# A change to a kernel

A Trainium2 kernel in Tile for eight cores. Each change is traced through the code before it is run; then its result is given, and at the end why.

## The inputs

From the reference program:

~~~python
D_MODEL = 2048
BATCH = 1
SEQ = 256
DEPTH = 1
HEAD_DIM = 128
N_MIX_HEADS = D_MODEL // HEAD_DIM
N_HEADS_A = 4
N_HEADS_B = 6
N_HEADS_C = 6
DILATED_PATTERNS = ((128, 1), (512, 4), (2048, 16))
C_HEADS_PER_PATTERN = N_HEADS_C // len(DILATED_PATTERNS)
OUT_WIDTH = (N_HEADS_A + N_HEADS_B + C_HEADS_PER_PATTERN) * HEAD_DIM
MOBA_BLOCK = 256
MOBA_TOPK = 3
MOBA_Q_CHUNK = 64
SB_Q_BLOCK = 128
ROPE_THETA = 10000.0
MEM_LEN = 256
CROSS_HEADS = 4
CROSS_HEAD_DIM = 128
D_FF = 4 * D_MODEL
RMS_EPS = 1e-6
NEG_INF = -1e30
kernel_name = "hybrid_moba_stickbreak_dilated_block"
_drawn_inputs = setup_float32
def setup_float32(seed: int = 0) -> dict:
    key = jax.random.key(0)
    ks = jax.random.split(key, 17)
    f32 = jnp.float32
    def nrm(k, shape, scale):
        return jax.random.normal(k, shape, f32) * scale
    def gain(k, shape):
        return 1.0 + 0.02 * jax.random.normal(k, shape, f32)
    cw = CROSS_HEADS * CROSS_HEAD_DIM
    return {
        "x": nrm(ks[0], (BATCH, SEQ, D_MODEL), 1.0),
        "mem": nrm(ks[1], (BATCH, MEM_LEN, D_MODEL), 1.0),
        "g_mix": gain(ks[2], (DEPTH, D_MODEL)),
        "w_in": nrm(ks[3], (DEPTH, D_MODEL, 3 * N_MIX_HEADS * HEAD_DIM), D_MODEL ** -0.5),
        "g_out_a": gain(ks[4], (DEPTH, N_HEADS_A * HEAD_DIM)),
        "g_out_b": gain(ks[5], (DEPTH, N_HEADS_B * HEAD_DIM)),
        "g_out_c": gain(ks[6], (DEPTH, C_HEADS_PER_PATTERN * HEAD_DIM)),
        "w_out": nrm(ks[7], (DEPTH, OUT_WIDTH, D_MODEL), OUT_WIDTH ** -0.5),
        "g_cross": gain(ks[8], (DEPTH, D_MODEL)),
        "g_mem": gain(ks[9], (D_MODEL,)),
        "w_cq": nrm(ks[10], (DEPTH, D_MODEL, cw), D_MODEL ** -0.5),
        "w_ckv": nrm(ks[11], (DEPTH, D_MODEL, 2 * cw), D_MODEL ** -0.5),
        "w_co": nrm(ks[12], (DEPTH, cw, D_MODEL), cw ** -0.5),
        "g_mlp": gain(ks[13], (DEPTH, D_MODEL)),
        "w_up": nrm(ks[14], (DEPTH, D_MODEL, D_FF), D_MODEL ** -0.5),
        "w_down": nrm(ks[15], (DEPTH, D_FF, D_MODEL), D_FF ** -0.5),
        "g_final": gain(ks[16], (D_MODEL,)),
    }
def setup_float32(seed=0):
    import zlib
    import numpy as np
    out = dict(_drawn_inputs(seed))
    spreads = {}
    factors = {'g_out_a': 6.711,
     'g_out_b': 5.355,
     'g_out_c': 8.0,
     'g_cross': 8.0,
     'g_mem': 8.0,
     'g_mlp': 10.331,
     'g_final': 8.506}
    for name, (base, spread) in spreads.items():
        noise = np.random.default_rng([zlib.crc32(name.encode()), seed]).standard_normal(out[name].shape)
        drawn = base * np.exp(spread * noise) if base else spread * noise
        out[name] = __import__('jax').numpy.asarray(drawn.astype(out[name].dtype))
    for name, factor in factors.items():
        out[name] = (out[name] * factor).astype(out[name].dtype)
    return out
def setup_inputs():
    return {k: jnp.asarray(v).astype(jnp.bfloat16) for k, v in setup_float32(0).items()}
~~~

## The kernel

This version passes the check below. Parts that the changes do not touch are left out, as marked.

~~~python
import numpy as np
import ml_dtypes
from concourse import mybir
import concourse.bass as bass
BF = mybir.dt.bfloat16
F32 = mybir.dt.float32
HF = mybir.dt.float16
U16 = mybir.dt.uint16
AF = mybir.ActivationFunctionType
ALU = mybir.AluOpType
AX = mybir.AxisListType
G8 = [list(range(8))]
ALLC = ("core_a", "core_b", "hbm")
NEG = -1.0e30
EPS = 1e-6
def input_shard_spec():
    return {
        "w_out": (None, None, ALLC),
        "w_cq": (None, ALLC, None),
        "w_ckv": (None, None, ("core_a", "core_b")),
        "mem": (None, "hbm", None),
        "w_co": (None, None, ALLC),
# ... lines 23 to 28 left out
def _tables():
# ... lines 30 to 33 left out
    trig = np.zeros((8, 128, 512), np.float32)
    flags = np.zeros((8, 128, 4), np.float32)
    tab = np.zeros((8, 128, 1024), np.float32)
    q = np.arange(256)[:, None]
    k = np.arange(256)[None, :]
    d = q - k
    for c in range(8):
        isA, isB, isC = c < 2, 2 <= c < 5, c >= 5
        if isB:
            trig[c, :, 0:256] = 1.0
            ok = d > 0
        else:
            trig[c, :, 0:256] = cos
            trig[c, :, 256:512] = sin
            ok = d >= 0
            if c == 5:
# ... lines 50 to 52 left out
            if c == 7:
                ok = ok & (d % 16 == 0)
        m = np.where(ok, 0.0, NEG).astype(np.float32)
        mt = m.T
        tab[c, :, 0:256] = mt[0:128, :]
        tab[c, :, 256:384] = mt[128:256, 128:256]
        tab[c, :, 384:512] = m[0:128, 0:128]
        tab[c, :, 512:768] = m[128:256, :]
        if isB:
            kk = np.arange(128)
            tab[c, :, 768:896] = -(kk[:, None] >= kk[None, :]).astype(np.float32)
            tab[c, :, 896:1024] = -1.0
        flags[c, :, 0] = float(not isB)
        flags[c, :, 1] = float(isA)
        flags[c, :, 2] = 1.0 - float(isA)
        flags[c, :, 3] = float(isC)
    sel = np.zeros((8, 128, 23), np.float32)
    for c in range(8):
        sel[c, :, 21] = float(c < 4)
        sel[c, :, 22] = float(c >= 4)
        sel[c, :, 20] = (1.0 / 512 if c < 2 else 1.0 / 768) ** 0.5
    for c in range(5):
        for h in range(2):
            sel[c, :, 10 * h + 2 * c + h] = 1.0
    ident = np.eye(128, dtype=np.float32)
    rot = np.zeros((128, 128), np.float32)
    for i in range(64):
        rot[i + 64, i] = -1.0
        rot[i, i + 64] = 1.0
    cst = np.concatenate([ident, rot], 1)
    return trig, np.concatenate([flags, sel], 2), tab, cst
def kernel(tc, ins, outs):
    nc = tc.nc
    V, S, P, T, Q = nc.vector, nc.scalar, nc.gpsimd, nc.tensor, nc.sync
    trig_np, flags_np, tab_np, cst_np = _tables()
    trig_d = nc.inline_tensor(trig_np.astype(np.float16), name="trig_d")
    flags_d = nc.inline_tensor(flags_np, name="flags_d")
    tab_d = nc.inline_tensor(tab_np.astype(ml_dtypes.bfloat16), name="tab_d")
    cst_d = nc.inline_tensor(cst_np.astype(ml_dtypes.bfloat16), name="cst_d")
    ENG = mybir.EngineType
    with tc.sbuf_pool(name="sb", bufs=1) as sb, tc.psum_pool(name="ps", bufs=1) as pp, \
            tc.manual_schedule(engines={ENG.PE, ENG.Activation, ENG.DVE, ENG.Pool, ENG.SP}):
        def st(name, shape, dt=BF, tag=None):
            return sb.tile(shape, dt, name=name, tag=tag or name)
        def acc(name, shape=(128, 512), dt=F32):
            return pp.tile(list(shape), dt, name=name, tag="acc", bufs=6)
        def tps(name, shape, dt=F32):
            return pp.tile(list(shape), dt, name=name, tag="tp", bufs=2)
        def after(load, trigger):
            tc.add_manual_dep(load.ins, trigger.ins.name,
                              mybir.DependencyInfo(mybir.DependencyClass.Sync, mybir.DependencyReason.DATA),
                              reason="load behind an exchange")
        gr = st("gr", [32, 128])
        S.dma_start(out=gr[0:16], in_=ins["g_mix"][0].rearrange("(c p) -> c p", p=128))
        cst = st("cst", [128, 256])
        S.dma_start(out=cst[:], in_=cst_d[:, :])
        S.preload_act_table_set("natural_log_exp_and_others")
        ident, rot = cst[:, 0:128], cst[:, 128:256]
        xs = st("xs", [128, 2, 2048])
        for t in range(2):
            for k in range(2):
                Q.dma_start(out=xs[:, t, k * 1024:(k + 1) * 1024],
                            in_=ins["x"][0, t * 128:(t + 1) * 128, k * 1024:(k + 1) * 1024])
        pid = Q.partition_id()
        w_in = ins["w_in"][0].rearrange("(c p) e -> p c e", p=128)
        wq, wk, wv = st("wq", [128, 16, 256]), st("wk", [128, 16, 256]), st("wv", [128, 16, 256])
        def load_win(w, off, order=(0, 1, 2, 3)):
            for i in order:
                Q.dma_start(out=w[:, 4 * i:4 * i + 4], in_=w_in[:, 4 * i:4 * i + 4, bass.ds(pid * 256 + off, 256)])
        load_win(wk, 2048, (0, 2, 1, 3))
        trig = st("trig", [128, 512], HF)
        Q.dma_start(out=trig[:], in_=trig_d.rearrange("c p f -> (c p) f")[bass.ds(pid * 128, 128), :])
        load_win(wq, 0)
        flags = st("flags", [128, 27], F32)
        Q.dma_start(out=flags[:], in_=flags_d.rearrange("c p f -> (c p) f")[bass.ds(pid * 128, 128), :])
        tab = st("tab", [128, 1024])
        Q.dma_start(out=tab[:], in_=tab_d.rearrange("c p f -> (c p) f")[bass.ds(pid * 128, 128), :])
        ms = st("ms", [128, 1, 2048])
        Q.dma_start(out=ms[:, 0], in_=ins["mem"][0])
        load_win(wv, 4096)
        wo = st("wo", [128, 12, 256])
        w_out = ins["w_out"][0].rearrange("(c p) e -> p c e", p=128)
        w_ckv = ins["w_ckv"][0].rearrange("(c p) e -> p c e", p=128)
        wkv = st("wkv", [128, 16, 256])
        Q.dma_start(out=wo[:, 0:4], in_=w_out[:, 0:4])
        xc = st("xc", [128, 2, 256])
        P.dma_start(out=gr[16:32], in_=ins["g_mem"].rearrange("(c p) -> c p", p=128))
        gr2 = st("gr2", [16, 128])
        P.dma_start(out=gr2[0:4], in_=ins["g_out_a"][0].rearrange("(c p) -> c p", p=128))
        P.dma_start(out=gr2[4:10], in_=ins["g_out_b"][0].rearrange("(c p) -> c p", p=128))
        P.dma_start(out=gr2[10:12], in_=ins["g_out_c"][0].rearrange("(c p) -> c p", p=128))
        P.dma_start(out=gr2[12:14], in_=ins["g_cross"][0].rearrange("(c p) -> c p", p=128))
        P.dma_start(out=gr2[14:16], in_=ins["g_mlp"][0].rearrange("(c p) -> c p", p=128))
        zero = st("zero", [128, 512])
        V.memset(zero[:], 0.0)
        wrm = tps("wrm", [128, 512])
        def warm(n):
            for _ in range(n):
                T.matmul(wrm[:], zero[:, 0:128], zero[:], start=True, stop=True)
        warm(10)
        cc1 = st("cc1", [128, 4], F32)
        V.memset(cc1[:, 0:1], EPS)
        V.memset(cc1[:, 1:2], 1.0)
        V.memset(cc1[:, 2:3], float(-0.5 * np.log(128.0)))
        epsc, onec, lsc = cc1[:, 0:1], cc1[:, 1:2], cc1[:, 2:3]
        ones = st("ones", [128, 128])
        V.memset(ones[:], 1.0)
        identh = st("identh", [128, 128], HF)
        def rstd(out, ss, n, bias=None):
            S.activation(out, ss, AF.Ln, bias=epsc, scale=1.0 / n)
            if bias is None:
                S.activation(out, out, AF.Exp, scale=-0.5)
            else:
                S.activation(out, out, AF.Exp, scale=-0.5, bias=bias)
        PCS = [(0, 0, 128), (0, 128, 128), (1, 0, 128), (1, 128, 96), (1, 224, 32)]
        XS = [4, 0, 0, 0, 0]
# ... lines 169 to 178 left out
        with tc.collective(replica_groups=G8, shared_outs=[e[:] for e in evs], sems=len(evs)) as cc:
            sems = dict(zip([id(e) for e in evs], cc.sems))
            AG = "R p f -> S p R f"
            A2A = "R p S f -> S p R f"
            def xchg(dst, src, **kw):
                sem = sems[id(dst)]
                inc = cc.remote_dma_broadcast_einops(dst[:].bitcast(U16), src[:].bitcast(U16), remote_sem=sem, **kw)
                trig_ = cc.last_trigger
                cc.wait_inc(sem, inc, acquire=[dst[:]])
                return trig_
# ... lines 189 to 192 left out
            junkv = st("junkv", [128, 512])
            def turn_pe(src, t, dg, g):
                tp = acc("tpx", (128, 4, 128))
                for c in range(4):
                    c2 = g * 4 + c
                    T.matmul(tp[:, c], src[:, t, c2 * 128:(c2 + 1) * 128], dg[:], start=(c == 0), stop=True, skip_group_check=True)
                return tp
            def turn_out(tp, dst, gains, t, g, on_act):
                if gains is None:
                    o = dst[:, g * 4:g * 4 + 4, t * 128:(t + 1) * 128]
                    S.activation(o, tp[:], AF.Copy) if on_act else V.tensor_copy(o, tp[:])
                elif on_act:
                    for c in range(4):
                        S.activation(dst[:, g * 4 + c, t * 128:(t + 1) * 128], tp[:, c], AF.Copy, scale=gains[:, g * 4 + c:g * 4 + c + 1])
                else:
                    V.tensor_tensor(dst[:, g * 4:g * 4 + 4, t * 128:(t + 1) * 128], tp[:],
                                    gains[:, g * 4:g * 4 + 4].unsqueeze(2).to_broadcast([128, 4, 128]), ALU.mult)
            def sq_part(src, t, k, ssq):
                o = k * 1024
                S.activation(junk[:, 0:512], src[:, t, o:o + 512], AF.Square, accum_out=ssq[:, 4 * t + 2 * k:4 * t + 2 * k + 1])
                V.scalar_tensor_tensor(junkv[:, 0:512], src[:, t, o + 512:o + 1024], 1.0, src[:, t, o + 512:o + 1024], ALU.mult, ALU.mult,
                                       accum_out=ssq[:, 4 * t + 2 * k + 1:4 * t + 2 * k + 2])
            ssx = st("ssx", [128, 8], F32)
            rx = st("rx", [128, 2], F32)
            hT = st("hT", [128, 16, 256], HF)
            dgx = [st(f"dgx{t}", [128, 128], HF) for t in range(2)]
            sq_part(xs, 0, 0, ssx)
            sq_part(xs, 0, 1, ssx)
            V.tensor_reduce(rx[:, 0:1], ssx[:, 0:4], AX.X, ALU.add)
            rstd(rx[:, 0:1], rx[:, 0:1], 2048.0)
            gp = tps("gp", [128, 32], BF)
            T.transpose(gp[:], gr[:], ident[0:32, 0:32])
            V.tensor_copy(gt[:, 0:32], gp[:])
            warm(3)
            sq_part(xs, 1, 0, ssx)
            V.tensor_scalar(dgx[0][:], ident, rx[:, 0:1], None, ALU.mult)
            tp0 = [turn_pe(xs, 0, dgx[0], g) for g in range(4)]
            warm(3)
            sq_part(xs, 1, 1, ssx)
            V.tensor_reduce(rx[:, 1:2], ssx[:, 4:8], AX.X, ALU.add)
            rstd(rx[:, 1:2], rx[:, 1:2], 2048.0)
            V.tensor_copy(identh[:], ident)
            turn_out(tp0[0], hT, gmix, 0, 0, False)
            turn_out(tp0[1], hT, gmix, 0, 1, True)
            V.tensor_scalar(dgx[1][:], ident, rx[:, 1:2], None, ALU.mult)
            turn_out(tp0[2], hT, gmix, 0, 2, False)
            turn_out(tp0[3], hT, gmix, 0, 3, False)
            tp1 = [turn_pe(xs, 1, dgx[1], g) for g in range(4)]
            for g in range(4):
                turn_out(tp1[g], hT, gmix, 1, g, g in (1, 3))
            kps = {}
            def projk(t, cs):
                if 0 in cs:
                    kps[t] = acc(f"kps{t}", (128, 2, 128))
                for c in cs:
                    for h in range(2):
                        T.matmul(kps[t][:, h], wk[:, c, h * 128:(h + 1) * 128], hT[:, c, t * 128:(t + 1) * 128],
                                 start=(c == 0 and h == 0), stop=(c == 15), skip_group_check=True)
            projk(0, range(16))
            ssm = st("ssm", [128, 4], F32)
            rm = st("rm", [128, 1], F32)
            dgme = st("dgme", [128, 128], HF)
            def rope_mul(pt, nm, a, n, tt=None):
                if tt is None:
                    tt = []
                b = 256 * len(tt)
                tt.append(st(f"t{len(tt)}{nm}", [128, 2, n], HF))
                V.tensor_tensor(tt[-1][:], pt[:], trig[:, b + a:b + a + n].unsqueeze(1).to_broadcast([128, 2, n]), ALU.mult)
                return tt if len(tt) == 2 else rope_mul(pt, nm, a, n, tt)
            def rope_sum(tt, nm, n, scale):
                rp = tps(f"rp{nm}", [128, 2, n])
                T.matmul(rp[:], ident, tt[0][:], start=True, stop=False)
                T.matmul(rp[:], rot, tt[1][:], start=False, stop=True)
                r = st(f"{nm}r", [128, 2, n], HF)
                S.activation(r[:], rp[:], AF.Copy, scale=scale)
                return r
            memT = st("memT", [128, 16, 128], HF, tag="xs")
            qps = {}
            def projq(t, cs):
                if 0 in cs:
                    qps[t] = acc(f"qps{t}", (128, 2, 128))
                for c in cs:
                    for h in range(2):
                        T.matmul(qps[t][:, h], wq[:, c, h * 128:(h + 1) * 128], hT[:, c, t * 128:(t + 1) * 128],
                                 start=(c == 0 and h == 0), stop=(c == 15), skip_group_check=True)
            vps = {}
            vv = st("vv", [128, 2, 2, 128], HF)
            def projv(t, cs):
                if 0 in cs:
                    vps[t] = acc(f"vps{t}", (128, 2, 128))
                for c in cs:
                    T.matmul(vps[t][:], hT[:, c, t * 128:(t + 1) * 128], wv[:, c], start=(c == 0), stop=(c == 15))
            gsel, gown = st("gsel", [128, 2, 10], F32), st("gown", [128, 2], F32)
            def gains():
                gp1 = tps("gp1", [128, 16], BF)
                T.transpose(gp1[:], gr2[:], ident[0:16, 0:16])
                V.tensor_copy(gt[:, 32:48], gp1[:])
                V.tensor_tensor(gsel[:], flags[:, 4:24].rearrange("p (h j) -> p h j", h=2),
                                gout[:, 0:10].unsqueeze(1).to_broadcast([128, 2, 10]), ALU.mult)
                V.tensor_reduce(gown[:], gsel[:], AX.X, ALU.add)
                V.tensor_scalar(gown[:], gown[:], fC, None, ALU.add)
            projq(0, range(16))
            kt = rope_mul(kps[0], "k0", 0, 128)
            kr = [rope_sum(kt, "k0", 128, 1.0), None]
            projk(1, range(0, 6))
            qt0 = rope_mul(qps[0], "q0", 0, 128)
            qr = [rope_sum(qt0, "q0", 128, float(128 ** -0.5)), None]
            sq_part(ms, 0, 0, ssm)
            sq_part(ms, 0, 1, ssm)
            projk(1, range(6, 10))
            NB = [128, 256]
            maskT, maskQ = [tab[:, 0:128], tab[:, 128:384]], [tab[:, 384:512], tab[:, 512:768]]
            negU, negO = tab[:, 768:896], tab[:, 896:1024]
            mnb = [st(f"mnb{t}", [128, 2]) for t in range(2)]
            m4 = [st(f"m4{t}", [128, 2], F32) for t in range(2)]
            zc = [st(f"zc{t}", [128, 2, NB[t]], F32) for t in range(2)]
            sp = [st(f"sp{t}", [128, 2, NB[t]], HF) for t in range(2)]
            pT = [st(f"pT{t}", [128, 2, NB[t]], HF) for t in range(2)]
            dgm = [st(f"dgm{t}", [128, 2, 128]) for t in range(2)]
            cfac = [st(f"cfac{t}", [128, 2], F32) for t in range(2)]
            mmin = [st(f"mmin{t}", [128, 2], F32) for t in range(2)]
# ... lines 314 to 317 left out
            PS = {}
            def att_sT(t):
                n = NB[t]
                sT[t] = acc(f"sT{t}", (128, 2, n))
                T.matmul(sT[t][:], ident, maskT[t].unsqueeze(1).to_broadcast([128, 2, n]), start=True, stop=False, skip_group_check=True)
                for h in range(2):
                    for b in range(t + 1):
                        T.matmul(sT[t][:, h, b * 128:(b + 1) * 128], kr[b][:, h], qr[t][:, h], start=False,
                                 stop=(h == 1 and b == t), skip_group_check=True)
                V.tensor_scalar(zc[t][:], sT[t][:], 40.0, None, ALU.min)
            def att_se(t):
                S.activation(zc[t][:], zc[t][:], AF.Exp)
            def att_sl(t):
                S.activation(zc[t][:], zc[t][:], AF.Ln, bias=onec)
            def att_sq(t):
                n = NB[t]
                sq[t] = acc(f"sq{t}", (128, 2, n))
                T.matmul(sq[t][:], ident, maskQ[t].unsqueeze(1).to_broadcast([128, 2, n]), start=True, stop=False, skip_group_check=True)
                for h in range(2):
                    for b in range(t + 1):
                        T.matmul(sq[t][:, h, b * 128:(b + 1) * 128], qr[t][:, h], kr[b][:, h], start=False, stop=(h == 1 and b == t), skip_group_check=True)
                pay = V.tensor_reduce(mnb[t][:], sq[t][:], AX.X, ALU.max, negate=True)
                P.tensor_scalar(m4[t][:], mnb[t][:], fS, None, ALU.mult)
                xchg(ev0[t], m4[t], repeat=AG)
                P.tensor_tensor(dgm[t][:], ident.unsqueeze(1).to_broadcast([128, 2, 128]), m4[t][:].unsqueeze(2).to_broadcast([128, 2, 128]), ALU.mult)
                return pay
            def att_sp(t):
                V.scalar_tensor_tensor(sp[t][:], sT[t][:], 60000.0, zc[t][:], ALU.min, ALU.max)
            def att_p(t):
                for b in range(t + 1):
                    T.matmul(sT[t][:, :, b * 128:(b + 1) * 128], ones[:], dgm[t][:], start=False, stop=False, skip_group_check=True)
                T.matmul(sT[t][:], negU, sp[t][:], start=False, stop=(t == 0), skip_group_check=True)
                if t:
                    T.matmul(sT[t][:, :, 0:128], negO, sp[t][:, :, 128:256], start=False, stop=True, skip_group_check=True)
                S.activation(pT[t][:], sT[t][:], AF.Exp)
            def att_v(t):
                S.activation(vv[:, t], vps[t][:], AF.Copy)
            def att_o1(t):
                V.tensor_reduce(mmin[t][:], ev0[t][:, 5:8].rearrange("p r h -> p h r"), AX.X, ALU.min)
                V.tensor_tensor(mmin[t][:], mmin[t][:], m4[t][:], ALU.subtract)
                S.activation(cfac[t][:], mmin[t][:], AF.Exp, scale=fC)
            def att_o2(t):
                lp[t] = tps(f"lp{t}", [128, 2])
                for h in range(2):
                    for b in range(t + 1):
                        T.matmul(lp[t][:, h:h + 1], pT[t][:, h, b * 128:(b + 1) * 128], ones[:, 0:1], start=(h == 0 and b == 0), stop=(b == t), skip_group_check=True)
                o = PS["o", t] = acc(f"o{t}", (128, 2, 128))
                for h in range(2):
                    for b in range(t + 1):
                        T.matmul(o[:, h], pT[t][:, h, b * 128:(b + 1) * 128], vv[:, b, h], start=(h == 0 and b == 0), stop=(b == t), skip_group_check=True)
                pes = pe1[t][:, 256:264].bitcast(F32)
                V.tensor_scalar(sc[t][:], lp[t][:], fA, nfA, ALU.mult, ALU.add)
                V.reciprocal(sc[t][:], sc[t][:])
                V.tensor_tensor(sc[t][:], sc[t][:], cfac[t][:], ALU.mult)
                V.tensor_tensor(pes[:, 2:4], lp[t][:], cfac[t][:], ALU.mult)
            def att_o3(t):
                V.tensor_tensor(os_[t][:], PS["o", t][:], sc[t][:].unsqueeze(2).to_broadcast([128, 2, 128]), ALU.mult)
            def att_send(t):
                pes = pe1[t][:, 256:264].bitcast(F32)
                tp = tps("tpo", [128, 2, 128], HF)
                for h in range(2):
                    T.transpose(tp[:, h], os_[t][:, h], identh[:])
                for h in range(2):
                    S.activation(junk[:, 0:128], os_[t][:, h], AF.Square, scale=fN, accum_out=pes[:, h:h + 1])
                pay = V.tensor_tensor(pe1[t][:, 0:256].rearrange("p (h q) -> p h q", h=2), tp[:],
                                      gown[:].unsqueeze(2).to_broadcast([128, 2, 128]), ALU.mult)
                xchg(ev1[t], pe1[t], repeat=AG)
                return pay
            att_sT(0)
            att_se(0)
            att_sl(0)
            t00 = att_sq(0)
            for i in range(3):
                after(Q.dma_start(out=wkv[:, 4 * i:4 * i + 4], in_=w_ckv[:, 4 * i:4 * i + 4]), t00)
            for i in range(1, 3):
                after(Q.dma_start(out=wo[:, 4 * i:4 * i + 4], in_=w_out[:, 4 * i:4 * i + 4]), t00)
            V.tensor_reduce(rm[:], ssm[:], AX.X, ALU.add)
            rstd(rm[:], rm[:], 2048.0)
            gains()
            projk(1, range(10, 16))
            projv(0, range(0, 8))
            att_sp(0)
            V.tensor_scalar(dgme[:], ident, rm[:], None, ALU.mult)
            att_p(0)
            att_o1(0)
            projv(0, range(8, 16))
            att_v(0)
            mtp = [turn_pe(ms, 0, dgme, g) for g in range(2)]
            turn_out(mtp[0], memT, gmem, 0, 0, False)
            att_o2(0)
            att_o3(0)
            mtp += [turn_pe(ms, 0, dgme, g) for g in range(2, 4)]
            turn_out(mtp[2], memT, gmem, 0, 2, True)
            projq(1, range(0, 6))
            t10 = att_send(0)
            turn_out(mtp[3], memT, gmem, 0, 3, True)
            kt = rope_mul(kps[1], "k1", 128, 128)
            projq(1, range(6, 14))
            kr[1] = rope_sum(kt, "k1", 128, 1.0)
            projq(1, range(14, 16))
            turn_out(mtp[1], memT, gmem, 0, 1, False)
            qt1 = rope_mul(qps[1], "q1", 128, 128)
            wcq = st("wcq", [128, 2, 512])
            wco = st("wco", [128, 4, 256])
            wup = st("wup", [128, 16, 1024])
            w_up = ins["w_up"][0].rearrange("(c p) e -> p c e", p=128)
            def load_up(a, b, trigger):
                for c in range(a, b):
                    after(Q.dma_start(out=wup[:, c], in_=w_up[:, c]), trigger)
            def load_cq(trigger):
                after(Q.dma_start(out=wcq[:], in_=ins["w_cq"][0].rearrange("(c p) e -> p c e", p=128)), trigger)
            def load_co(trigger):
                after(Q.dma_start(out=wco[:], in_=ins["w_co"][0].rearrange("(c p) e -> p c e", p=128)), trigger)
            kc, vc, vT = st("kc", [128, 256], HF), st("vc", [128, 256], HF), st("vT", [128, 256], HF)
            pe7 = st("pe7", [128, 8, 128], HF)
            kvt = st("kvt", [128, 256], HF)
            def kvproj(cs):
                if 0 in cs:
                    PS["kv"] = [acc(f"kvp{h}", (128, 128)) for h in range(2)]
                for c in cs:
                    for h in range(2):
                        T.matmul(PS["kv"][h][:], wkv[:, c, h * 128:(h + 1) * 128], memT[:, c], start=(c == 0), stop=(c == 15))
            def kvsend():
                pv = pe7[:].rearrange("p (a l b) t -> p a l b t", a=2, l=2)
                pay = None
                for h in range(2):
                    o, i_ = pv[:, :, h], PS["kv"][h][:].unsqueeze(1).unsqueeze(1).to_broadcast([128, 2, 2, 128])
                    pay = S.activation(o, i_, AF.Copy) if h else V.tensor_copy(o, i_)
                xchg(ev7, pe7, rearrange=A2A)
                return pay
            def kvpick():
                V.tensor_scalar(kvt[:], ev7[:, 0:2].rearrange("p r t -> p (r t)"), fH0, None, ALU.mult)
                V.scalar_tensor_tensor(kc[:], ev7[:, 2:4].rearrange("p r t -> p (r t)"), fH1, kvt[:], ALU.mult, ALU.add)
                P.tensor_scalar(vt2[:, 0], ev7[:, 4:6].rearrange("p r t -> p (r t)"), fH0, None, ALU.mult)
                P.tensor_scalar(vt2[:, 1], ev7[:, 6:8].rearrange("p r t -> p (r t)"), fH1, None, ALU.mult)
                P.tensor_tensor(vT[:], vt2[:, 0], vt2[:, 1], ALU.add)
            vt2 = st("vt2", [128, 2, 256], HF)
            def vturn():
                vp = acc("vtp", (128, 2, 128), HF)
                for j in range(2):
                    T.transpose(vp[:, j], vT[:, j * 128:(j + 1) * 128], identh[:])
                S.activation(vc[:], vp[:].rearrange("p t d -> p (t d)"), AF.Copy)
# ... lines 460 to 470 left out
            def op1(t):
                e = ev1[t]
                es = e[:, :, 256:264].bitcast(F32)
                mt, msq = (st(f"{n}{t}", [128, 2, 128], HF) for n in ("mix", "msq"))
                mf = mt[:].rearrange("p h t -> p (h t)")
                V.tensor_tensor(mf, e[:, 5, 0:256], e[:, 6, 0:256], ALU.add)
                V.tensor_tensor(mf, mf, e[:, 7, 0:256], ALU.add)
                S.activation(msq[:], mt[:], AF.Square, scale=1.0 / 16)
                PS["mg", t], PS["msq", t] = mt, msq
            def op1b(t):
                es = ev1[t][:, :, 256:264].bitcast(F32)
                V.tensor_reduce(Lr[t][:], es[:, 5:8, 2:4].rearrange("p r s -> p s r"), AX.X, ALU.add)
                V.reciprocal(Lr[t][:], Lr[t][:])
                V.tensor_reduce(ss[t][:, 0:1], es[:, 0:2, 0:2], AX.XY, ALU.add)
                V.tensor_reduce(ss[t][:, 1:2], es[:, 2:5, 0:2], AX.XY, ALU.add)
                rstd(ss[t][:, 0:2], ss[t][:, 0:2], 1.0)
            def op2(t, Rs):
                e = ev1[t]
                if 0 in Rs:
                    PS["pAB", t] = [acc(f"pAB{t}{i}", (128, 256)) for i in range(2)]
                pAB = PS["pAB", t]
                for R in Rs:
                    for h in range(2):
                        T.matmul(pAB[int(R > 1)][:], e[:, R, h * 128:(h + 1) * 128], wo[:, 2 * R + h],
                                 start=(R in (0, 2) and h == 0), stop=(h == 1 and R in (1, 4)))
            def op3a(t):
                pC = PS["pC", t] = acc(f"pC{t}", (128, 2, 256))
                for h in range(2):
                    T.matmul(pC[:, h], PS["mg", t][:, h], woc[:, h], start=(h == 0), stop=True, skip_group_check=True)
            def op3b(t):
                csp = PS["cs", t] = tps("cs", [128, 2])
                for h in range(2):
                    T.matmul(csp[:, h:h + 1], PS["msq", t][:, h], ones[:, 0:1], start=(h == 0), stop=True, skip_group_check=True)
            pcs = [st(f"pcs{t}", [128, 256], HF) for t in range(2)]
            def op4(t):
                S.activation(pcs[t][:], PS["pC", t][:, 0], AF.Copy, scale=Lr[t][:, 0:1])
                V.tensor_tensor(tl[t][:], Lr[t][:], PS["cs", t][:], ALU.mult)
                V.scalar_tensor_tensor(tl[t][:], tl[t][:], 1.0, Lr[t][:], ALU.mult, ALU.mult, accum_out=ss[t][:, 2:3])
                rstd(ss[t][:, 2:3], ss[t][:, 2:3], 1.0)
                V.scalar_tensor_tensor(pcs[t][:], PS["pC", t][:, 1], Lr[t][:, 1:2], pcs[t][:], ALU.mult, ALU.add)
            def op5(t):
                for i in range(2):
                    S.activation(p16[t][:, i], PS["pAB", t][i][:], AF.Copy, scale=ss[t][:, i:i + 1])
            def op6(t):
                V.tensor_scalar(p16[t][:, 2], pcs[t][:], ss[t][:, 2:3], None, ALU.mult)
            def x1a(t):
                x1T = PS["x1T", t] = acc(f"x1T{t}", (128, 2, 128))
                for i in (4, 0, 2, 1):
                    for j in range(2):
                        src = xc[:, t, j * 128:(j + 1) * 128] if i == 4 else p16[t][:, i, j * 128:(j + 1) * 128]
                        T.matmul(x1T[:, j], src, ident if i == 4 else identh[:], start=(i == 4 and j == 0), stop=(i == 1), skip_group_check=True)
                V.tensor_tensor(x1g[t][:], x1T[:], gcr.unsqueeze(2).to_broadcast([128, 2, 128]), ALU.mult)
            def x1s(t):
                S.activation(xsq[t][:], PS["x1T", t][:], AF.Square)
            def xsum(t):
                V.tensor_tensor(x2[t][:], xc[:, t], p16[t][:, 0], ALU.add)
                V.tensor_tensor(x2[t][:], x2[t][:], p16[t][:, 1], ALU.add)
                V.tensor_tensor(x2[t][:], x2[t][:], p16[t][:, 2], ALU.add)
            def x1b(t):
                qp = [acc(f"qp{t}{g}", (128, 2, 128)) for g in range(2)]
                for h in range(4):
                    for j in range(2):
                        T.matmul(qp[h // 2][:, h % 2], wcq[:, j, h * 128:(h + 1) * 128], x1g[t][:, j],
                                 start=(h % 2 == 0 and j == 0), stop=(j == 1), skip_group_check=True)
                s1p = tps("s1p", [64, 2])
                for u in range(2):
                    for j in range(2):
                        T.matmul(s1p[:, u:u + 1], xsq[t][:, j, u * 64:(u + 1) * 64], ones[:, 0:1], start=(u == 0 and j == 0), stop=(j == 1), skip_group_check=True)
                V.tensor_copy(pe2[t][:, 0:4, 0:64], qp[0][:].rearrange("p h (u q) -> p (h u) q", u=2))
                S.activation(pe2[t][:, 4:8, 0:64], qp[1][:].rearrange("p h (u q) -> p (h u) q", u=2), AF.Copy)
                pay = V.tensor_copy(pe2[t][0:64, :, 64:66].bitcast(F32).rearrange("p (h u) o -> p h (u o)", h=4),
                              s1p[:].unsqueeze(1).to_broadcast([64, 4, 2]))
                xchg(ev2[t], pe2[t], rearrange=A2A)
                return pay
            def x1c(t):
                V.tensor_tensor(x1m[t][:], PS["x1T", t][:], gml.unsqueeze(2).to_broadcast([128, 2, 128]), ALU.mult)
# ... lines 547 to 569 left out
            def cr2(t):
                ptp = tps("ptp", [128, 2, 64], HF)
                for j in range(2):
                    T.transpose(ptp[:, j], px[t][:, j * 128:(j + 1) * 128], identh[0:64, 0:64])
                PS["ptp", t] = ptp
            def cr3a(t):
                V.tensor_copy(pxT[t][:], PS["ptp", t][:])
# ... lines 577 to 608 left out
            def load_down(a, b, gate=None):
                for k in range(a, b):
# ... lines 611 to 614 left out
                    if gate is not None:
                        after(ld, gate)
                    wdn.append(wdt[i][:, k % 2])
            wdt = {}
            up = {}
            u2 = [st(f"u2{t}", [128, 8, 128]) for t in range(2)]
            def mlp_up(t, cs):
                if 0 in cs:
                    up[t] = [acc(f"up{t}{b}", (128, 4, 128)) for b in range(2)]
                for c in cs:
                    for f in range(8):
                        T.matmul(up[t][f // 4][:, f % 4], wup[:, c, f * 128:(f + 1) * 128], ev4[t][:, c // 2, (c % 2) * 128:(c % 2) * 128 + 128],
                                 start=(c == 0 and f % 4 == 0), stop=(c == 15), skip_group_check=True)
            def mlp_act(t):
                for b in range(2):
                    ur = st(f"ur{b}", [128, 4, 128], F32)
                    S.activation(ur[:], up[t][b][:], AF.Relu)
                    V.tensor_tensor(u2[t][:, 4 * b:4 * b + 4], ur[:], ur[:], ALU.mult)
            woc = st("woc", [128, 2, 256], HF)
            after(Q.dma_start(out=xc[:], in_=ins["x"][0].rearrange("(t p) d -> p t d", p=128)[:, :, bass.ds(pid * 256, 256)]), t10)
            after(Q.dma_start(out=wkv[:, 12:16], in_=w_ckv[:, 12:16]), t10)
            load_cq(t10)
            load_up(0, 5, t10)
            P.tensor_tensor(woc[:], wo[:, 10:12], gout[:, 10:12].unsqueeze(2).to_broadcast([128, 2, 256]), ALU.mult)
            kvproj(range(0, 8))
            op2(0, range(0, 2))
            op1(0)
            op1b(0)
            qr[1] = rope_sum(qt1, "q1", 128, float(128 ** -0.5))
            op2(0, range(2, 3))
            op3a(0)
            op3b(0)
            op4(0)
# ... lines 648 to 650 left out
            att_se(1)
            op6(0)
            t01 = att_sq(1)
            kvproj(range(8, 11))
            x1a(0)
            att_sl(1)
            x1s(0)
            att_sp(1)
            kvproj(range(11, 16))
            t20 = x1b(0)
            t7 = kvsend()
            load_co(t7)
            load_up(5, 10, t7)
            att_o1(1)
            att_p(1)
            projv(1, range(0, 10))
            cr0(0)
            projv(1, range(10, 16))
            kvpick()
            att_v(1)
            cr1(0)
            att_o2(1)
            att_o3(1)
            warm(2)
            vturn()
            cr2(0)
            cr3a(0)
            t11 = att_send(1)
            t30 = cr3(0)
            load_up(10, 12, t30)
            warm(6)
            x1c(0)
            xsum(0)
# ... lines 684 to 777 left out
            def store(t, a, b):
                return Q.dma_start(out=outs[0][0, t * 128:(t + 1) * 128, a * 256:b * 256], in_=ot[t][:, a:b].rearrange("p r e -> p (r e)"))
# ... lines 780 to 794 left out
~~~

## The check

Each version is built for the chip and then run in the instruction-level simulator with its race detector on. The run must end, and the outputs must be finite and agree with the reference within bounds. A version can fail by a data race, a semaphore race, a deadlock, NaN or inf, wrong values, a read of memory that it has not written, or a refusal by the build. The simulator fills memory that was never written with NaN and refuses most reads of bytes that still belong to an earlier tile. Tile gives a tile its slot at its first write; tiles of one tag take their slots in the order in which the code first writes them, while other ready work may be reordered; a deadlock over slots is found when the kernel is built.

## Change 1, to the kernel above

~~~diff
--- before.py
+++ after.py
@@ -54,14 +54,15 @@
                 ok = ok & (d % 16 == 0)
         m = np.where(ok, 0.0, NEG).astype(np.float32)
         mt = m.T
-        tab[c, :, 0:256] = mt[0:128, :]
-        tab[c, :, 256:384] = mt[128:256, 128:256]
-        tab[c, :, 384:512] = m[0:128, 0:128]
-        tab[c, :, 512:768] = m[128:256, :]
+        tab[c, :, 0:128] = mt[0:128, 0:128]
+        tab[c, :, 128:256] = m[0:128, 0:128]
         if isB:
             kk = np.arange(128)
-            tab[c, :, 768:896] = -(kk[:, None] >= kk[None, :]).astype(np.float32)
-            tab[c, :, 896:1024] = -1.0
+            tab[c, :, 256:384] = -(kk[:, None] >= kk[None, :]).astype(np.float32)
+            tab[c, :, 384:512] = -1.0
+        tab[c, :, 512:640] = mt[0:128, 128:256]
+        tab[c, :, 640:768] = mt[128:256, 128:256]
+        tab[c, :, 768:1024] = m[128:256, :]
         flags[c, :, 0] = float(not isB)
         flags[c, :, 1] = float(isA)
         flags[c, :, 2] = 1.0 - float(isA)
@@ -102,47 +103,48 @@
             tc.add_manual_dep(load.ins, trigger.ins.name,
                               mybir.DependencyInfo(mybir.DependencyClass.Sync, mybir.DependencyReason.DATA),
                               reason="load behind an exchange")
-        gr = st("gr", [32, 128])
-        S.dma_start(out=gr[0:16], in_=ins["g_mix"][0].rearrange("(c p) -> c p", p=128))
+        gr = st("gr", [16, 128])
+        S.dma_start(out=gr[:], in_=ins["g_mix"][0].rearrange("(c p) -> c p", p=128))
         cst = st("cst", [128, 256])
-        S.dma_start(out=cst[:], in_=cst_d[:, :])
+        Q.dma_start(out=cst[:], in_=cst_d[:, :])
         S.preload_act_table_set("natural_log_exp_and_others")
         ident, rot = cst[:, 0:128], cst[:, 128:256]
         xs = st("xs", [128, 2, 2048])
-        for t in range(2):
-            for k in range(2):
-                Q.dma_start(out=xs[:, t, k * 1024:(k + 1) * 1024],
-                            in_=ins["x"][0, t * 128:(t + 1) * 128, k * 1024:(k + 1) * 1024])
+        def load_x(t):
+            return [Q.dma_start(out=xs[:, t, k * 1024:(k + 1) * 1024],
+                                in_=ins["x"][0, t * 128:(t + 1) * 128, k * 1024:(k + 1) * 1024]) for k in range(2)]
+        load_x(0)
         pid = Q.partition_id()
         w_in = ins["w_in"][0].rearrange("(c p) e -> p c e", p=128)
         wq, wk, wv = st("wq", [128, 16, 256]), st("wk", [128, 16, 256]), st("wv", [128, 16, 256])
-        def load_win(w, off, order=(0, 1, 2, 3)):
-            for i in order:
+        def load_win(w, off):
+            for i in range(4):
                 Q.dma_start(out=w[:, 4 * i:4 * i + 4], in_=w_in[:, 4 * i:4 * i + 4, bass.ds(pid * 256 + off, 256)])
-        load_win(wk, 2048, (0, 2, 1, 3))
+        load_win(wk, 2048)
         trig = st("trig", [128, 512], HF)
         Q.dma_start(out=trig[:], in_=trig_d.rearrange("c p f -> (c p) f")[bass.ds(pid * 128, 128), :])
         load_win(wq, 0)
         flags = st("flags", [128, 27], F32)
         Q.dma_start(out=flags[:], in_=flags_d.rearrange("c p f -> (c p) f")[bass.ds(pid * 128, 128), :])
         tab = st("tab", [128, 1024])
-        Q.dma_start(out=tab[:], in_=tab_d.rearrange("c p f -> (c p) f")[bass.ds(pid * 128, 128), :])
+        def load_tab(k):
+            return Q.dma_start(out=tab[:, k * 512:(k + 1) * 512],
+                               in_=tab_d.rearrange("c p f -> (c p) f")[bass.ds(pid * 128, 128), k * 512:(k + 1) * 512])
+        load_tab(0)
+        load_win(wv, 4096)
         ms = st("ms", [128, 1, 2048])
-        Q.dma_start(out=ms[:, 0], in_=ins["mem"][0])
-        load_win(wv, 4096)
         wo = st("wo", [128, 12, 256])
         w_out = ins["w_out"][0].rearrange("(c p) e -> p c e", p=128)
         w_ckv = ins["w_ckv"][0].rearrange("(c p) e -> p c e", p=128)
         wkv = st("wkv", [128, 16, 256])
-        Q.dma_start(out=wo[:, 0:4], in_=w_out[:, 0:4])
         xc = st("xc", [128, 2, 256])
-        P.dma_start(out=gr[16:32], in_=ins["g_mem"].rearrange("(c p) -> c p", p=128))
-        gr2 = st("gr2", [16, 128])
+        gr2 = st("gr2", [32, 128])
         P.dma_start(out=gr2[0:4], in_=ins["g_out_a"][0].rearrange("(c p) -> c p", p=128))
         P.dma_start(out=gr2[4:10], in_=ins["g_out_b"][0].rearrange("(c p) -> c p", p=128))
         P.dma_start(out=gr2[10:12], in_=ins["g_out_c"][0].rearrange("(c p) -> c p", p=128))
         P.dma_start(out=gr2[12:14], in_=ins["g_cross"][0].rearrange("(c p) -> c p", p=128))
         P.dma_start(out=gr2[14:16], in_=ins["g_mlp"][0].rearrange("(c p) -> c p", p=128))
+        P.dma_start(out=gr2[16:32], in_=ins["g_mem"].rearrange("(c p) -> c p", p=128))
         zero = st("zero", [128, 512])
         V.memset(zero[:], 0.0)
         wrm = tps("wrm", [128, 512])
@@ -214,32 +216,28 @@
                                        accum_out=ssq[:, 4 * t + 2 * k + 1:4 * t + 2 * k + 2])
             ssx = st("ssx", [128, 8], F32)
             rx = st("rx", [128, 2], F32)
-            hT = st("hT", [128, 16, 256], HF)
+            hT = st("hT", [128, 16, 256])
             dgx = [st(f"dgx{t}", [128, 128], HF) for t in range(2)]
-            sq_part(xs, 0, 0, ssx)
-            sq_part(xs, 0, 1, ssx)
+            trr = [st(f"trr{t}", [128, 2, 128], F32, tag="trr") for t in range(2)]
+            def xscale(t):
+                V.tensor_scalar(dgx[t][:], ident, rx[:, t:t + 1], None, ALU.mult)
+            def ropescale(t):
+                rb = tps(f"rb{t}", [128, 128])
+                T.matmul(rb[:], ones[:], dgx[t][:], start=True, stop=True)
+                V.tensor_tensor(trr[t][:], trig[:].rearrange("p (s n) -> p s n", s=2)[:, :, t * 128:(t + 1) * 128],
+                                rb[:].unsqueeze(1).to_broadcast([128, 2, 128]), ALU.mult)
+            gp = tps("gp", [128, 16], BF)
+            T.transpose(gp[:], gr[:], ident[0:16, 0:16])
+            V.tensor_copy(gt[:, 0:16], gp[:])
+            for k in range(4):
+                S.activation(junk[:], xs[:, 0, k * 512:(k + 1) * 512], AF.Square, accum_out=ssx[:, k:k + 1])
+            tp0 = [turn_pe(xs, 0, ident, g) for g in range(4)]
+            for g in range(4):
+                turn_out(tp0[g], hT, gmix, 0, g, False)
             V.tensor_reduce(rx[:, 0:1], ssx[:, 0:4], AX.X, ALU.add)
             rstd(rx[:, 0:1], rx[:, 0:1], 2048.0)
-            gp = tps("gp", [128, 32], BF)
-            T.transpose(gp[:], gr[:], ident[0:32, 0:32])
-            V.tensor_copy(gt[:, 0:32], gp[:])
-            warm(3)
-            sq_part(xs, 1, 0, ssx)
-            V.tensor_scalar(dgx[0][:], ident, rx[:, 0:1], None, ALU.mult)
-            tp0 = [turn_pe(xs, 0, dgx[0], g) for g in range(4)]
-            warm(3)
-            sq_part(xs, 1, 1, ssx)
-            V.tensor_reduce(rx[:, 1:2], ssx[:, 4:8], AX.X, ALU.add)
-            rstd(rx[:, 1:2], rx[:, 1:2], 2048.0)
             V.tensor_copy(identh[:], ident)
-            turn_out(tp0[0], hT, gmix, 0, 0, False)
-            turn_out(tp0[1], hT, gmix, 0, 1, True)
-            V.tensor_scalar(dgx[1][:], ident, rx[:, 1:2], None, ALU.mult)
-            turn_out(tp0[2], hT, gmix, 0, 2, False)
-            turn_out(tp0[3], hT, gmix, 0, 3, False)
-            tp1 = [turn_pe(xs, 1, dgx[1], g) for g in range(4)]
-            for g in range(4):
-                turn_out(tp1[g], hT, gmix, 1, g, g in (1, 3))
+            xscale(0)
             kps = {}
             def projk(t, cs):
                 if 0 in cs:
@@ -248,17 +246,18 @@
                     for h in range(2):
                         T.matmul(kps[t][:, h], wk[:, c, h * 128:(h + 1) * 128], hT[:, c, t * 128:(t + 1) * 128],
                                  start=(c == 0 and h == 0), stop=(c == 15), skip_group_check=True)
-            projk(0, range(16))
+            projk(0, range(0, 12))
+            ropescale(0)
+            projk(0, range(12, 16))
             ssm = st("ssm", [128, 4], F32)
             rm = st("rm", [128, 1], F32)
             dgme = st("dgme", [128, 128], HF)
-            def rope_mul(pt, nm, a, n, tt=None):
-                if tt is None:
-                    tt = []
-                b = 256 * len(tt)
-                tt.append(st(f"t{len(tt)}{nm}", [128, 2, n], HF))
-                V.tensor_tensor(tt[-1][:], pt[:], trig[:, b + a:b + a + n].unsqueeze(1).to_broadcast([128, 2, n]), ALU.mult)
-                return tt if len(tt) == 2 else rope_mul(pt, nm, a, n, tt)
+            def rope_mul(pt, nm, t):
+                tt = []
+                for i in range(2):
+                    tt.append(st(f"t{i}{nm}", [128, 2, 128], HF))
+                    V.tensor_tensor(tt[i][:], pt[:], trr[t][:, i].unsqueeze(1).to_broadcast([128, 2, 128]), ALU.mult)
+                return tt
             def rope_sum(tt, nm, n, scale):
                 rp = tps(f"rp{nm}", [128, 2, n])
                 T.matmul(rp[:], ident, tt[0][:], start=True, stop=False)
@@ -284,25 +283,24 @@
                     T.matmul(vps[t][:], hT[:, c, t * 128:(t + 1) * 128], wv[:, c], start=(c == 0), stop=(c == 15))
             gsel, gown = st("gsel", [128, 2, 10], F32), st("gown", [128, 2], F32)
             def gains():
-                gp1 = tps("gp1", [128, 16], BF)
-                T.transpose(gp1[:], gr2[:], ident[0:16, 0:16])
-                V.tensor_copy(gt[:, 32:48], gp1[:])
+                gp1 = tps("gp1", [128, 32], BF)
+                T.transpose(gp1[:], gr2[:], ident[0:32, 0:32])
+                V.tensor_copy(gt[:, 32:48], gp1[:, 0:16])
+                V.tensor_copy(gt[:, 16:32], gp1[:, 16:32])
                 V.tensor_tensor(gsel[:], flags[:, 4:24].rearrange("p (h j) -> p h j", h=2),
                                 gout[:, 0:10].unsqueeze(1).to_broadcast([128, 2, 10]), ALU.mult)
                 V.tensor_reduce(gown[:], gsel[:], AX.X, ALU.add)
                 V.tensor_scalar(gown[:], gown[:], fC, None, ALU.add)
-            projq(0, range(16))
-            kt = rope_mul(kps[0], "k0", 0, 128)
+            kt = rope_mul(kps[0], "k0", 0)
+            projq(0, range(0, 8))
             kr = [rope_sum(kt, "k0", 128, 1.0), None]
-            projk(1, range(0, 6))
-            qt0 = rope_mul(qps[0], "q0", 0, 128)
+            projq(0, range(8, 16))
+            qt0 = rope_mul(qps[0], "q0", 0)
+            warm(4)
             qr = [rope_sum(qt0, "q0", 128, float(128 ** -0.5)), None]
-            sq_part(ms, 0, 0, ssm)
-            sq_part(ms, 0, 1, ssm)
-            projk(1, range(6, 10))
             NB = [128, 256]
-            maskT, maskQ = [tab[:, 0:128], tab[:, 128:384]], [tab[:, 384:512], tab[:, 512:768]]
-            negU, negO = tab[:, 768:896], tab[:, 896:1024]
+            maskT, maskQ = [tab[:, 0:128], tab[:, 512:768]], [tab[:, 128:256], tab[:, 768:1024]]
+            negU, negO = tab[:, 256:384], tab[:, 384:512]
             mnb = [st(f"mnb{t}", [128, 2]) for t in range(2)]
             m4 = [st(f"m4{t}", [128, 2], F32) for t in range(2)]
             zc = [st(f"zc{t}", [128, 2, NB[t]], F32) for t in range(2)]
@@ -337,9 +335,9 @@
                     for b in range(t + 1):
                         T.matmul(sq[t][:, h, b * 128:(b + 1) * 128], qr[t][:, h], kr[b][:, h], start=False, stop=(h == 1 and b == t), skip_group_check=True)
                 pay = V.tensor_reduce(mnb[t][:], sq[t][:], AX.X, ALU.max, negate=True)
-                P.tensor_scalar(m4[t][:], mnb[t][:], fS, None, ALU.mult)
+                V.tensor_scalar(m4[t][:], mnb[t][:], fS, None, ALU.mult)
                 xchg(ev0[t], m4[t], repeat=AG)
-                P.tensor_tensor(dgm[t][:], ident.unsqueeze(1).to_broadcast([128, 2, 128]), m4[t][:].unsqueeze(2).to_broadcast([128, 2, 128]), ALU.mult)
+                V.tensor_tensor(dgm[t][:], ident.unsqueeze(1).to_broadcast([128, 2, 128]), m4[t][:].unsqueeze(2).to_broadcast([128, 2, 128]), ALU.mult)
                 return pay
             def att_sp(t):
                 V.scalar_tensor_tensor(sp[t][:], sT[t][:], 60000.0, zc[t][:], ALU.min, ALU.max)
@@ -351,7 +349,7 @@
                     T.matmul(sT[t][:, :, 0:128], negO, sp[t][:, :, 128:256], start=False, stop=True, skip_group_check=True)
                 S.activation(pT[t][:], sT[t][:], AF.Exp)
             def att_v(t):
-                S.activation(vv[:, t], vps[t][:], AF.Copy)
+                S.activation(vv[:, t], vps[t][:], AF.Copy, scale=rx[:, t:t + 1])
             def att_o1(t):
                 V.tensor_reduce(mmin[t][:], ev0[t][:, 5:8].rearrange("p r h -> p h r"), AX.X, ALU.min)
                 V.tensor_tensor(mmin[t][:], mmin[t][:], m4[t][:], ALU.subtract)
@@ -387,36 +385,41 @@
             att_se(0)
             att_sl(0)
             t00 = att_sq(0)
+            for ld in load_x(1):
+                after(ld, t00)
             for i in range(3):
-                after(Q.dma_start(out=wkv[:, 4 * i:4 * i + 4], in_=w_ckv[:, 4 * i:4 * i + 4]), t00)
-            for i in range(1, 3):
                 after(Q.dma_start(out=wo[:, 4 * i:4 * i + 4], in_=w_out[:, 4 * i:4 * i + 4]), t00)
-            V.tensor_reduce(rm[:], ssm[:], AX.X, ALU.add)
-            rstd(rm[:], rm[:], 2048.0)
             gains()
-            projk(1, range(10, 16))
-            projv(0, range(0, 8))
+            projv(0, range(0, 12))
             att_sp(0)
-            V.tensor_scalar(dgme[:], ident, rm[:], None, ALU.mult)
             att_p(0)
+            projv(0, range(12, 16))
+            att_v(0)
             att_o1(0)
-            projv(0, range(8, 16))
-            att_v(0)
-            mtp = [turn_pe(ms, 0, dgme, g) for g in range(2)]
-            turn_out(mtp[0], memT, gmem, 0, 0, False)
+            tp1 = [turn_pe(xs, 1, ident, g) for g in range(2)]
+            turn_out(tp1[0], hT, gmix, 1, 0, False)
             att_o2(0)
             att_o3(0)
-            mtp += [turn_pe(ms, 0, dgme, g) for g in range(2, 4)]
-            turn_out(mtp[2], memT, gmem, 0, 2, True)
-            projq(1, range(0, 6))
+            sq_part(xs, 1, 0, ssx)
+            tp1 += [turn_pe(xs, 1, ident, g) for g in range(2, 4)]
             t10 = att_send(0)
-            turn_out(mtp[3], memT, gmem, 0, 3, True)
-            kt = rope_mul(kps[1], "k1", 128, 128)
-            projq(1, range(6, 14))
+            turn_out(tp1[1], hT, gmix, 1, 1, False)
+            turn_out(tp1[2], hT, gmix, 1, 2, True)
+            turn_out(tp1[3], hT, gmix, 1, 3, False)
+            after(load_tab(1), t10)
+            for k in range(2):
+                after(Q.dma_start(out=ms[:, 0, k * 1024:(k + 1) * 1024], in_=ins["mem"][0][:, k * 1024:(k + 1) * 1024]), t10)
+            sq_part(xs, 1, 1, ssx)
+            V.tensor_reduce(rx[:, 1:2], ssx[:, 4:8], AX.X, ALU.add)
+            rstd(rx[:, 1:2], rx[:, 1:2], 2048.0)
+            xscale(1)
+            projk(1, range(0, 16))
+            ropescale(1)
+            kt = rope_mul(kps[1], "k1", 1)
+            projq(1, range(0, 8))
             kr[1] = rope_sum(kt, "k1", 128, 1.0)
-            projq(1, range(14, 16))
-            turn_out(mtp[1], memT, gmem, 0, 1, False)
-            qt1 = rope_mul(qps[1], "q1", 128, 128)
+            projq(1, range(8, 16))
+            qt1 = rope_mul(qps[1], "q1", 1)
             wcq = st("wcq", [128, 2, 512])
             wco = st("wco", [128, 4, 256])
             wup = st("wup", [128, 16, 1024])
@@ -632,15 +635,15 @@
                     V.tensor_tensor(u2[t][:, 4 * b:4 * b + 4], ur[:], ur[:], ALU.mult)
             woc = st("woc", [128, 2, 256], HF)
             after(Q.dma_start(out=xc[:], in_=ins["x"][0].rearrange("(t p) d -> p t d", p=128)[:, :, bass.ds(pid * 256, 256)]), t10)
-            after(Q.dma_start(out=wkv[:, 12:16], in_=w_ckv[:, 12:16]), t10)
+            for i in range(4):
+                after(Q.dma_start(out=wkv[:, 4 * i:4 * i + 4], in_=w_ckv[:, 4 * i:4 * i + 4]), t10)
             load_cq(t10)
-            load_up(0, 5, t10)
             P.tensor_tensor(woc[:], wo[:, 10:12], gout[:, 10:12].unsqueeze(2).to_broadcast([128, 2, 256]), ALU.mult)
-            kvproj(range(0, 8))
             op2(0, range(0, 2))
             op1(0)
             op1b(0)
             qr[1] = rope_sum(qt1, "q1", 128, float(128 ** -0.5))
+            sq_part(ms, 0, 0, ssm)
             op2(0, range(2, 3))
             op3a(0)
             op3b(0)
@@ -651,16 +654,23 @@
             att_se(1)
             op6(0)
             t01 = att_sq(1)
-            kvproj(range(8, 11))
+            sq_part(ms, 0, 1, ssm)
+            V.tensor_reduce(rm[:], ssm[:], AX.X, ALU.add)
+            rstd(rm[:], rm[:], 2048.0)
+            V.tensor_scalar(dgme[:], ident, rm[:], None, ALU.mult)
             x1a(0)
             att_sl(1)
             x1s(0)
+            mtp = [turn_pe(ms, 0, dgme, g) for g in range(4)]
+            t20 = x1b(0)
+            load_up(0, 3, t20)
             att_sp(1)
-            kvproj(range(11, 16))
-            t20 = x1b(0)
+            for g in range(4):
+                turn_out(mtp[g], memT, gmem, 0, g, g in (1, 3))
+            kvproj(range(0, 16))
             t7 = kvsend()
             load_co(t7)
-            load_up(5, 10, t7)
+            load_up(3, 10, t7)
             att_o1(1)
             att_p(1)
             projv(1, range(0, 10))
~~~

### Trace

1. Hunks in diff order:
   - `_tables`: the columns of `tab` are permuted.
   - Loads: `gr` shrinks to 16 rows and `gr2` grows to 32. `cst` moves to the SP queue. `xs` half 1, `tab` half 1, `ms` and `wo[:, 0:4]` are deferred.
   - Front: `hT` becomes bf16, `turn_pe` takes `ident`, and `trr` (tag "trr") and `rb` (tag "tp") are new.
   - Rope: `rope_mul` reads `trr`. `gains` moves 32 columns.
   - `m4` and `dgm` move from Pool to Vector. `att_v` gains a scale.
   - Middle: `tp1` replaces `mtp` inside attention block 0. `load_tab(1)` and `ms` wait on `t10`.
   - Tail: four `mtp` tiles (tag "acc") now precede `x1b(0)`, and `kvproj` follows it.

2. Do the table slices match? The old `maskT[1]` was columns 128:384, that is `mt[0:128,128:256]` followed by `mt[128:256,128:256]`. The new one is 512:768, with the same two blocks at 512 and 640. `maskQ[1]` is 768:1024 = `m[128:256]`. `negU` and `negO` are 256:384 and 384:512. `maskT[0]` and `maskQ[0]` are 0:128 and 128:256. All block 0 columns lie in `load_tab(0)`. `att_sT(1)` reads the other half, written by `load_tab(1)` earlier in the code, and Tile tracks that read.

3. Does leaving the normaliser out of `hT` lose it? `tp0` is now x transposed, and `turn_out` multiplies by `gmix`. `ropescale(t)` computes `ones.T @ dgx[t]`, so every row holds rx of token n. `trr[t]` is the trig slice times that, at `[128,2,128]`. K and Q are laid out dim by token, so the column scale is the token scale. V has tokens on partitions, and `scale=rx[:, t:t + 1]` fits. Group B has cos 1 and sin 0, and works too. `ropescale` reads one PSUM tensor and one SBUF tensor, within the Vector engine's limit.

4. Gains: `gr2[16:32]` holds `g_mem`, and after the 32-wide transpose `gp1[:, 16:32]` goes to `gt[:, 16:32]`. The first use of `gmem` is `turn_out(mtp...)`, long after `gains()`. The line defining `gmem` is left out, but the old code filled those columns from `g_mem` as well. `junk[:]` takes a 512-wide input; its shape is in the left-out lines 189 to 192.

5. Does the shared slot of "xs" break? `memT` carries `tag="xs"` with one buffer. The last reads of `xs` are `turn_pe(xs, 1, ident, g)` and `sq_part(xs, 1, 1, ssx)`. `memT` is first written at `turn_out(mtp[g], memT, ...)`, much later. The "trr" slot passes from `trr[0]` (last read by `rope_mul(qps[0], "q0", 0)`) to `trr[1]` in `ropescale(1)`. Both handovers follow code order.

6. Do the gated loads block the SP queue? Its order is: loads on `t00`, then `tab`, `ms`, `xc`, `wkv` and `wcq` on `t10`, then `wup` 0 to 2 on `t20`, then `wco` and more `wup` on `t7`. `t00` needs only ungated loads. `t10` needs block 0 only. `t20` needs `wcq` and `xc`, already queued. `t7` needs `wkv`, queued under `t10`. No load waits on one behind it.

7. "tp" has two slots, and `wrm` keeps one because `warm(2)` and `warm(6)` come late. The rest pass through the other: `gp`, `rb0`, `rpk0`, `rpq0`, `gp1`, `lp0`, `tpo`, `rb1`, `rpk1`, `rpq1`, `cs`, `s1p`. Each is read before the next first write in the code. `rb0` is consumed by the `trr[0]` multiply before `rpk0`; `lp0` by the `pes` multiply before `tpo`. This tag holds.

8. "acc" has six slots (`bufs=6`), one bank each. Early trips: `tp0` takes four, and all four are turned out before `kps0`. Then `kps0` and `qps0` are read by `rope_mul`, giving two at most. A middle trip: `sT0` and `sq0`, then `sT0` and `vps0`; after `att_p(0)` and `att_v(0)` both are free. `tp1[0]` and `tp1[1]` take two, `o0` joins `tp1[1]`, and `tp1[2]` and `tp1[3]` follow with `o0` already read by `att_o3(0)`. `kps1` and `qps1` follow. Never more than six.

9. The last trip, around `x1b(0)`. `att_se(1)` reads `zc[1]`, which only `att_sT(1)` writes, so `sT1` was allocated earlier, within the left-out lines 648 to 650. `sT1` stays live to `att_sp(1)` and `att_p(1)`, both after `x1b(0)`. `sq1` is released by its max-reduce. `x1a(0)` allocates `x1T0`, still read by `x1c(0)` near the end. `op5` must have read `pAB0` before `x1a` uses `p16`, and `op4` has read `pC0`. That leaves two live tiles.

10. Then comes `mtp = [turn_pe(ms, 0, dgme, g) for g in range(4)]`: four first writes, live count 2 + 4 = 6. Next, `t20 = x1b(0)` opens `qp = [acc(f"qp{t}{g}", ...) for g in range(2)]`, needing a seventh and eighth slot. What could free one? `mtp[0]` and `mtp[2]` go free by Vector `turn_out`, `mtp[1]` and `mtp[3]` by ScalarE; all four stand after `x1b(0)` and `att_sp(1)`.

11. Is there a cycle? Vector's stream: `V.tensor_copy(pe2[t][:, 0:4, 0:64], qp[0]...)`, then `att_sp(1)`, then `turn_out(mtp[0])`. ScalarE's: the `AF.Copy` of `qp[1]`, then `turn_out(mtp[1])`. TensorE's write of `qp[0]` waits for a slot; Vector's copy waits for that write; the turn-out that frees the slot waits behind the copy. ScalarE closes the same loop. `sT1` and `x1T0` also end behind these. The old code counted `kv` 2 + `sT1` + `x1T0` + `qp` 2 = 6 here, exactly full.

12. Could reordering break the cycle? `turn_out(mtp[0])` depends only on `mtp[0]`, `gmem` and the free "xs" slot, so a scheduler free to lift it above the `qp` copy would escape. But `tc.manual_schedule(engines={ENG.PE, ENG.Activation, ENG.DVE, ENG.Pool, ENG.SP})` names every engine concerned, which reads as holding each to the written order. Some doubt stays.

13. Remaining places: `kvproj(range(0, 16))` follows all four turn-outs, so `memT` is complete. `m4` on Vector takes legal operands, and `dgm` reads two inputs both starting at partition 0. The added `trr` slot is 2 KiB at most.

14. Forecast: the arithmetic, masks and loads hold. The one fault found is eight "acc" tiles wanted from six slots at `x1b(0)`, with every release behind the blocked copies. Under written order it is certain on every run, and the build should report a deadlock over slots.

Verdict before the run: it deadlocks (chance of passing: 24 in 100).

### Result

The version deadlocked.

~~~text
concourse.bass_interp.DeadlockException: Deadlock detected!
Tile qp00_704 (needed by I-706, InstMatmult from kernel.py::536) is waiting for a slot of tag 'acc' of pool 'ps' (bufs=6); all of that tag's slots are held by sT1_640, tpx_684, tpx_689, tpx_694, tpx_699, x1T0_672.
If the tiles on a line above must be live at the same time, raise bufs= for their tag or give some of them another tag.
Core 0, ins I-707, InstMatmult from kernel.py::536 deadlocked waiting for instruction I-706, InstMatmult from kernel.py::536 to start in instruction I-707
Core 0, ins I-708, InstMatmult from kernel.py::536 deadlocked waiting for instruction I-707, InstMatmult from kernel.py::536 to start in instruction I-708
Core 0, ins I-712, InstMatmult from kernel.py::536 deadlocked waiting for instruction I-711, InstMatmult from kernels/tile_own_3
~~~

## Trying a fix

Steps 9 to 11 found it: `qp00` waits for an 'acc' slot while `sT1`, `x1T0` and the four `tpx` tiles hold all six. The repair must open at most two `mtp` tiles before `x1b(0)`; the other two can follow in the slots that `qp` gives back.

~~~diff
--- before.py
+++ after.py
@@ -662,7 +662,8 @@
             att_sl(1)
             x1s(0)
-            mtp = [turn_pe(ms, 0, dgme, g) for g in range(4)]
+            mtp = [turn_pe(ms, 0, dgme, g) for g in range(2)]
             t20 = x1b(0)
             load_up(0, 3, t20)
+            mtp += [turn_pe(ms, 0, dgme, g) for g in range(2, 4)]
             att_sp(1)
             for g in range(4):
~~~

At `x1b(0)` the count is `sT1`, `x1T0`, two `mtp` and two `qp`, exactly six. The last two `mtp` tiles wait only for the copies out of `qp`, which stand earlier on Vector and ScalarE. All four are turned out before `kvproj`, which needs two slots beside `sT1` and `x1T0`. A fault hidden until now in the left-out tail remains the chief risk, and it weighs little. Chance of passing: 87 in 100.

The patched version gave wrong values.

~~~text
AssertionError: relative error 2.088808e-02 > 2e-2
assert 0.020888075609142225 < 0.02
~~~

### A second try, on top of the first

The run shows the first fault gone: the version now ends, and an error that the deadlock hid appears. The relative error is 2.088808e-02 against a bound of 2e-2, finite and over by about 4 percent, which looks like rounding rather than a misplaced slice. Change 1 sets off such a loss in `hT = st("hT", [128, 16, 256])`: the default of `st` is `BF`, where the old line had `HF`. A bf16 value keeps 8 significant bits, an fp16 value 11, and `hT` feeds `projk`, `projq` and `projv`, so the scores under `AF.Exp` take the loss too. Moving the normaliser adds little: `dgx` was fp16 before, `trr` is fp32 and `ident` is exact. The repair has to restore the fp16 store of `hT`; the deferred normaliser can stay.

~~~diff
--- before.py
+++ after.py
@@ -217,5 +217,5 @@
             ssx = st("ssx", [128, 8], F32)
             rx = st("rx", [128, 2], F32)
-            hT = st("hT", [128, 16, 256])
+            hT = st("hT", [128, 16, 256], HF)
             dgx = [st(f"dgx{t}", [128, 128], HF) for t in range(2)]
             trr = [st(f"trr{t}", [128, 2, 128], F32, tag="trr") for t in range(2)]
~~~

With `HF` the rounding of `hT` is eight times finer, as in the version that passed. Range is safe: x is drawn at unit scale and `g_mix` lies near 1, so the unnormalised products stay far below the fp16 limit. Two-byte elements leave the space total unchanged, and fp16 against bf16 weights was used before. The risk is that the old margin was thin and that another rounding holds part of the excess. Chance of passing: 85 in 100.

The patched version passed the check.

Restoring `HF` brought the error within the bound, with the first patch in place. This bears out the cause, though the patched version was not run on a chip. The two patches cure both faults; they add no wait beyond the reuse of slots. They give up the bf16 `hT` and having all four memory turns ahead of `x1b(0)`. The first try was too strict that at most two `mtp` tiles may be opened before `x1b(0)`: more may be opened there if enough are turned out first, since what counts is how many are live.

## Why change 1 failed

The rule for the deadlock is stated under "The check" and in the code: tag "acc" has `bufs=6`, and a tile's first write needs a free slot. Before the change the four memory turns were all turned out before the first `kvproj`. At `x1b(0)` the kernel held two `kvp` tiles, `sT1`, `x1T0` and two `qp`: six, just enough.

The second fault is one of precision. A stored intermediate rounds to its tile's dtype, and fp32 accumulation in PSUM does not bring the lost bits back. The old `HF` on `hT` kept that rounding small enough for the 2e-2 bound. The run with bf16 ended just outside it, and the one-line return to fp16 ended inside it.

The trace in hindsight. The deadlock was forecast rightly, and steps 10 and 11 decided it. Step 14 was wrong that the arithmetic holds: behind the deadlock the bf16 `hT` missed the error bound. Step 1 names that change of dtype, but step 3 checks only where the normaliser goes, not how finely `hT` is stored.

Step 9 is wrong that only `att_sT(1)` writes `zc[1]`: `att_se(1)` and `att_sl(1)` also write it, in place, but `att_sT(1)` is the only writer ahead of them, so the inference holds. Step 6 is incomplete: in the written order `att_send(0)` also stands behind reads of `xs` half 1, gated on `t00`, and `x1b(0)` behind reads of `ms`, gated on `t10`; both loads are queued ahead, so its conclusion stands. The list in step 7 stops at `s1p`, though `lp1`, `ptp` and a second `tpo` follow in the printed lines.

Step 9 placed the allocation of `sT1` in left-out lines; the message confirms that it held a slot when `qp00` asked for one. Step 12 guessed that `tc.manual_schedule` keeps each engine in written order; the result fits, since no turn-out was lifted above the `qp` copies. The `junk` shape in step 4 rested on left-out lines. The failing version produced no program, so steps 2 to 7 were not run in it; the patched version, which keeps those lines apart from the `hT` dtype, passed.

To carry over. When a change moves several first writes of one pool tag ahead of another user of that tag, list the tiles live at the next first write and find, for each, the last access, which frees it. If the sum exceeds `bufs`, the engines keep the written order, and every freeing access waits, directly or through the written order of the engines, for the write that needs the slot, the build deadlocks. A deadlock also hides the values: weigh each changed dtype of an intermediate against the error bound as a separate question.
